# A change to a kernel

A Trainium2 kernel in raw Bass for eight cores. Each change is traced through the code before it is run; then its result is given, and at the end why.

## The inputs

From the reference program:

~~~python
D_MODEL = 1024
BATCH = 8
SEQ = 2048
DEPTH = 1
RET_HEADS = 4
RET_QK_DIM = D_MODEL // RET_HEADS
RET_V_DIM = 2 * RET_QK_DIM
RET_CHUNK = 128
DIFF_HEAD_DIM = 64
DIFF_HEADS = D_MODEL // (2 * DIFF_HEAD_DIM)
DIFF_V_DIM = 2 * DIFF_HEAD_DIM
Q_BLOCK = 128
D_FF = 2816
N_BRANCH = 2
N_SUB = 3
N_MOD = 3
EPS = 1e-6
RET_QK_W = RET_HEADS * RET_QK_DIM
RET_V_W = RET_HEADS * RET_V_DIM
DIFF_QK_W = DIFF_HEADS * 2 * DIFF_HEAD_DIM
DIFF_V_W = DIFF_HEADS * DIFF_V_DIM
GATE_W = N_BRANCH * D_MODEL
IN_W = 2 * RET_QK_W + 2 * RET_V_W + 2 * DIFF_QK_W + DIFF_V_W + GATE_W
SPLIT_POINTS = (
    RET_QK_W,
    2 * RET_QK_W,
    2 * RET_QK_W + RET_V_W,
    2 * RET_QK_W + 2 * RET_V_W,
    2 * RET_QK_W + 2 * RET_V_W + DIFF_QK_W,
    2 * RET_QK_W + 2 * RET_V_W + 2 * DIFF_QK_W,
    2 * RET_QK_W + 2 * RET_V_W + 2 * DIFF_QK_W + DIFF_V_W,
)
def setup_inputs(seed: int = 0) -> dict:
    key = jax.random.key(seed)
    ks = jax.random.split(key, 18)
    L, D, F = DEPTH, D_MODEL, D_FF
    nrm = lambda k, shape, fan_in: jax.random.normal(k, shape, jnp.float32) * fan_in ** -0.5
    return {
        "x": jax.random.normal(ks[0], (BATCH, SEQ, D), jnp.float32),
        "c": jax.random.normal(ks[1], (BATCH, D), jnp.float32),
        "w_cond": nrm(ks[2], (L, D, N_SUB * N_MOD * D), D),
        "b_cond": 0.01 * jax.random.normal(ks[3], (L, N_SUB * N_MOD * D), jnp.float32),
        "g_norm": 1.0 + 0.02 * jax.random.normal(ks[4], (L, N_SUB, D), jnp.float32),
        "w_ffn1_in": nrm(ks[5], (L, D, 2 * F), D),
        "w_ffn1_out": nrm(ks[6], (L, F, D), F),
        "w_in": nrm(ks[7], (L, D, IN_W), D),
        "w_ret_out": nrm(ks[8], (L, RET_V_W, D), RET_V_W),
        "diff_lambda": 0.1 * jax.random.normal(ks[9], (L, 4, DIFF_HEAD_DIM), jnp.float32),
        "diff_subln": 1.0 + 0.02 * jax.random.normal(ks[10], (L, DIFF_V_DIM), jnp.float32),
        "w_diff_out": nrm(ks[11], (L, DIFF_V_W, D), DIFF_V_W),
        "w_out": nrm(ks[12], (L, D, D), D),
        "w_ffn2_in": nrm(ks[13], (L, D, 2 * F), D),
        "w_ffn2_out": nrm(ks[14], (L, F, D), F),
        "g_final": 1.0 + 0.02 * jax.random.normal(ks[15], (D,), jnp.float32),
    }
~~~

## The kernel

This version passes the check below. Parts that the changes do not touch are left out, as marked.

~~~python
import contextlib
import numpy as np
import ml_dtypes
import concourse.bass as bass
import concourse.mybir as mybir
from concourse.bass_utils import run_bass_kernel_spmd
dt = mybir.dt
AF = mybir.ActivationFunctionType
ALU = mybir.AluOpType
AX = mybir.AxisListType
F32, BF16 = dt.float32, dt.bfloat16
D = 1024
S = 2048
# ... lines 14 to 16 left out
NB = S // 512
# ... lines 18 to 53 left out
def wA_free(eng, s, k):
# ... lines 55 to 59 left out
    elif k < 10:
        eng.wait_ge(s.r_pj, 48 * (k - 6) + 47)
    elif k < 14:
# ... lines 63 to 65 left out
def wB_free(eng, s, k):
# ... lines 67 to 71 left out
    elif k < 9:
        eng.wait_ge(s.r_pj, 48 * (k - 5) + 48)
    elif k < 17:
        eng.wait_ge(s.d_pj, 12 * (k - 9) + 12)
    elif k < 21:
# ... lines 77 to 79 left out
def tsl(tb, n=512):
# ... lines 81 to 152 left out
def pe_mod0(pe, t, s):
    pe.wait_ge(s.cact, 1)
    for g in range(2):
        pe.wait_ge(s.wM[g], 16)
        w = t.wM[g][:, :].rearrange("p (k c) -> p k c", k=KC)
        for fc in range(KC):
            col = g * 8 + fc
            for kc in range(KC):
                i = pe.matmul(t.ps[7][:, col:col + 1], lhsT=w[:, kc, fc * 128:(fc + 1) * 128],
                              rhs=t.c_bf[:, kc:kc + 1], start=kc == 0, stop=kc == KC - 1)
    i.then_inc(s.mod_w, 1)
def pe_mod_half(pe, t, s, n):
    g, half = divmod(n, 2)
    g += 2
    pe.wait_ge(s.wC, 16 * (n + 1))
    if n == 0:
        pe.wait_ge(s.mod, 1)
    elif n == 2:
        pe.wait_ge(s.mod, 3)
    w = t.wC[:, :].rearrange("p (k c) -> p k c", k=KC)
    for f4 in range(4):
        col = g * 8 + half * 4 + f4
        for kc in range(KC):
            i = pe.matmul(t.ps[7][:, col:col + 1], lhsT=w[:, kc, f4 * 128:(f4 + 1) * 128],
                          rhs=t.c_bf[:, kc:kc + 1], start=kc == 0, stop=kc == KC - 1)
    i.then_inc(s.wC_done, 1)
def pool_mod_half(pool, d, t, s, n):
    g, half = divmod(n, 2)
    g += 2
    if n:
        pool.wait_ge(s.wC_done, n)
    src = d.wcond[:, g * D + half * 512:g * D + (half + 1) * 512]
    pool.dma_start(out=t.wC[:, :].rearrange("p (k c) -> p k c", k=KC), in_=rows(src, KC)).then_inc(s.wC, 16)
def dve_gs(dve, t, s, i):
    c0 = i * 24
    dve.scalar_tensor_tensor(out=t.gs[:, i * 8:i * 8 + 8], in0=t.modT[:, c0 + 8:c0 + 16], scalar=1.0,
                             in1=t.gnorm[:, i * 8:i * 8 + 8], op0=ALU.add, op1=ALU.mult).then_inc(s.mod, 1)
def dve_gate(dve, t, s, i):
    c0 = i * 24
    dve.tensor_scalar(out=t.gatef[:, i * 8:i * 8 + 8], in0=t.modT[:, c0 + 16:c0 + 24],
                      scalar1=1.0 if i == 1 else 0.5, scalar2=None, op0=ALU.mult).then_inc(s.mod, 1)
def dve_mod0(dve, t, s):
    dve.wait_ge(s.mod_w, 1)
    dve.wait_ge(s.const0, 3 * 16)
    dve.tensor_tensor(out=t.modT[:, 0:16], in0=t.ps[7][:, 0:16], in1=t.bcond[:, 0:16], op=ALU.add).then_inc(s.mod, 1)
    dve.wait_ge(s.mod, 1)
    dve_gs(dve, t, s, 0)
    dve.wait_ge(s.mod, 2)
def dve_mod_gate0(dve, t, s):
    dve.wait_ge(s.wC_done, 2)
    dve.tensor_tensor(out=t.modT[:, 16:24], in0=t.ps[7][:, 16:24], in1=t.bcond[:, 16:24], op=ALU.add).then_inc(s.mod, 1)
    dve.wait_ge(s.mod, 3)
    dve_gate(dve, t, s, 0)
    dve.wait_ge(s.mod, 4)
def dve_mod12(dve, t, s):
    dve.wait_ge(s.wC_done, 14)
    dve.tensor_tensor(out=t.modT[:, 24:72], in0=t.ps[7][:, 24:72], in1=t.bcond[:, 24:72], op=ALU.add).then_inc(s.mod, 1)
    dve.wait_ge(s.mod, 5)
    for i in (1, 2):
        dve_gs(dve, t, s, i)
        dve_gate(dve, t, s, i)
    dve.wait_ge(s.mod, 9)
DC_ORDER = [0, 1, 2, 3, 5, 6, 7, 4]
def norm_chunk(i, j):
    return DC_ORDER[j] if i == 2 else j
def x_ready(eng, s, i, tb, j):
    if i == 0:
        eng.wait_ge(s.x_act if j < 4 else s.x_dve, 4 * tb + 4)
    elif i == 2:
        eng.wait_ge(s.m_res, 8 * (25 + 2 * tb) + j + 1)
    else:
        eng.wait_ge(s.f_res[0 if i == 1 else 2], NOUT - 32 + tb * 8 + j + 1)
def stat_bank(t, i, tb):
    if i == 0:
        return t.ps[6 if tb % 2 == 0 else 3]
    return t.ps[4 if i == 2 and tb < 2 else 7]
def rstd_of(t, i, tb):
    return t.rstd0[tb] if i == 0 else t.rstd[tb % 2]
# ... lines 231 to 237 stand in the diff
def pool_norm_sum(pool, t, s, i, tb):
    for j in range(1, 8):
        n = 8 * tb + j
        pool.wait_ge(s.n_sq[i], n + 1)
        if j == 1 and tb:
            pool.wait_ge(s.n_mm[i], tb)
        if j > 1:
# ... lines 245 to 267 stand in the diff
                   bias=t.eps[:, 0:1]).then_inc(s.n_sd[i], 1)
def dve_norm_rstd(dve, t, s, i, tb):
    dve.wait_ge(s.n_sd[i], tb + 1)
    r = rstd_of(t, i, tb)
    dve.reciprocal(out=r[:, :], in_=r[:, :]).then_inc(s.n_rs[i], 1)
    dve.wait_ge(s.n_rs[i], tb + 1)
def dve_norm_x(dve, t, s, i, tb, dc):
    n = tb * KC + dc
    x = t.xT[:, dc, tsl(tb)]
    if i == 3:
        dve.scalar_tensor_tensor(out=x, in0=x, scalar=t.gfin[:, dc:dc + 1], in1=rstd_of(t, i, tb)[:, :],
                                 op0=ALU.mult, op1=ALU.mult).then_inc(s.nT[i], 1)
        return
    if n >= 2:
        dve.wait_ge(s.nA[i], n - 1)
    dve.scalar_tensor_tensor(out=t.ntmp[n % 2][:, :], in0=x, scalar=t.gs[:, i * 8 + dc:i * 8 + dc + 1],
                             in1=rstd_of(t, i, tb)[:, :], op0=ALU.mult, op1=ALU.mult).then_inc(s.nT[i], 1)
def act_norm_h(act, t, s, i, tb, dc):
    n = tb * KC + dc
    act.wait_ge(s.nT[i], n + 1)
    act.activation(out=t.hT[:, dc, tsl(tb)], in_=t.ntmp[n % 2][:, :], func=AF.Identity,
                   bias=t.modT[:, i * 24 + dc:i * 24 + dc + 1]).then_inc(s.nA[i], 1)
OUT_BANK = [4 + m % 3 for m in range(128)] + [(2, 3, 6, 4, 5)[m % 5] for m in range(32)]
OUT_PREV = [max([q for q in range(m) if OUT_BANK[q] == OUT_BANK[m]], default=None) for m in range(NOUT)]
def pool_ffn_in(pool, d, t, s, i, c):
    wi = d.wf_in[0 if i == 0 else 1]
    f0, fw = FG[c]
    ka = A_FFN[i] + c
    wA_free(pool, s, ka)
    for part in range(2):
        v = t.wA[ka % 2][:, part * KC * fw:(part + 1) * KC * fw].rearrange("p (k c) -> p k c", k=KC)
        pool.dma_start(out=v, in_=rows(wi[:, part * DFF + f0:part * DFF + f0 + fw], KC)).then_inc(s.wA[ka % 2], 16)
def pool_ffn_out(pool, d, t, s, i, c):
    wo = d.wf_out[0 if i == 0 else 1]
    f0, fw = FG[c]
    kb = B_FFN[i] + c
    wB_free(pool, s, kb)
    v = t.wB[kb % 2][:, 0:NF[c] * D].rearrange("p (k c) -> p k c", k=NF[c])
    pool.dma_start(out=v, in_=rows(wo[f0:f0 + fw, :], NF[c])).then_inc(s.wB[kb % 2], 16)
def pool_ffn1(pool, d, t, s):
    pool_ffn_in(pool, d, t, s, 0, 2)
    for c in range(1, 6):
        pool_mod_half(pool, d, t, s, 3 * c - 2)
        if c < 5:
            pool_mod_half(pool, d, t, s, 3 * c - 1)
            if c + 2 < 6:
                pool_ffn_in(pool, d, t, s, 0, c + 2)
            pool_mod_half(pool, d, t, s, 3 * c)
            if c + 1 < 6:
                pool_ffn_out(pool, d, t, s, 0, c + 1)
        if c == 4:
# ... lines 319 to 326 stand in the diff
    for tb in range(3):
        pool_norm_sum(pool, t, s, 2, tb)
    pool_ffn_in(pool, d, t, s, 2, 1)
    pool_ffn_out(pool, d, t, s, 2, 1)
    pool_norm_sum(pool, t, s, 2, 3)
def pool_ffn2(pool, d, t, s):
# ... lines 333 to 340 stand in the diff
    wa, wb = (t.wA[ka % 2][:, q * KC * fw:(q + 1) * KC * fw].rearrange("p (k c) -> p k c", k=KC) for q in range(2))
    if tb == 0:
        pe.wait_ge(s.wA[ka % 2], landed(A_PARTS, ka))
    if c == 0:
        pe.wait_ge(s.nA[i], (tb + 1) * KC)
    if i == 2 and c == 0 and tb == 0:
        pe.wait_ge(s.m_res, 256)
    for ft in range(nf):
        n = PAIR0[c, tb] + ft
        pa, pb = t.ps[n % 2], t.ps[2 + n % 2]
        if n >= 2:
            pe.wait_ge(s.f_silu[i], n - 1)
        for kc in range(KC):
            a = pe.matmul(pa[:, :], lhsT=wa[:, kc, ft * 128:(ft + 1) * 128], rhs=t.hT[:, kc, tsl(tb)],
                          start=kc == 0, stop=kc == KC - 1)
        a.then_inc(s.f_pa[i], 1)
        if n >= 2:
            pe.wait_ge(s.f_act[i], n - 1)
        for kc in range(KC):
            b = pe.matmul(pb[:, :], lhsT=wb[:, kc, ft * 128:(ft + 1) * 128], rhs=t.hT[:, kc, tsl(tb)],
                          start=kc == 0, stop=kc == KC - 1)
        b.then_inc(s.f_pb[i], 1)
def pe_ffn_out(pe, t, s, i, chunks, tb, dc):
    c = chunks[0]
    m = 32 * c + tb * KC + dc
    if tb == 0 and dc == 0:
        for q in chunks:
            kb = B_FFN[i] + q
            pe.wait_ge(s.wB[kb % 2], landed(B_PARTS, kb))
    if dc == 0:
        pe.wait_ge(s.f_act[i], PAIR0[chunks[-1], tb] + NF[chunks[-1]])
    if m >= 128 and OUT_BANK[m] < 4 and m < 133:
        pe.wait_ge(s.f_act[i], NPAIR)
    elif OUT_PREV[m] is not None:
        pe.wait_ge(s.f_res[i], OUT_PREV[m] + 1)
    po = t.ps[OUT_BANK[m]]
    terms = [(q, ft) for q in chunks for ft in range(NF[q])]
    for q, ft in terms:
        wo = t.wB[(B_FFN[i] + q) % 2][:, 0:NF[q] * D].rearrange("p (k c) -> p k c", k=NF[q])
        o = pe.matmul(po[:, :], lhsT=wo[:, ft, dc * 128:(dc + 1) * 128], rhs=t.actb[q % 2][:, ft, tsl(tb)],
                      start=(q, ft) == terms[0], stop=(q, ft) == terms[-1])
    o.then_inc(s.f_po[i], 1)
# ... lines 383 to 389 stand in the diff
        if 1 <= c < 5 and tb == 3:
            for m in range(32):
                pe_ffn_out(pe, t, s, i, (c - 1,), m // 8, m % 8)
                if i == 0 and m == 15:
                    pe_mod_half(pe, t, s, 3 * c - 1)
def act_ffn_in(act, t, s, i, c, tb):
    for ft in range(NF[c]):
        n = PAIR0[c, tb] + ft
        act.wait_ge(s.f_pa[i], n + 1)
        if n >= 2:
            act.wait_ge(s.f_act[i], n - 1)
        act.activation(out=t.sa[n % 2][:, :], in_=t.ps[n % 2][:, :], func=AF.Silu).then_inc(s.f_silu[i], 1)
def dve_ffn_in(dve, t, s, i, c, tb):
    for ft in range(NF[c]):
        n = PAIR0[c, tb] + ft
        dve.wait_ge(s.f_pb[i], n + 1)
        dve.wait_ge(s.f_silu[i], n + 1)
        if c >= 2 and tb == 0 and ft == 0:
            dve.wait_ge(s.f_po[i], ffn_out_end(c - 2))
        dve.tensor_tensor(out=t.actb[c % 2][:, ft, tsl(tb)], in0=t.ps[2 + n % 2][:, :], in1=t.sa[n % 2][:, :],
                          op=ALU.mult).then_inc(s.f_act[i], 1)
def dve_ffn_res(dve, t, s, i, m):
    dc, tb = m % 8, m // 8 % 4
    if m % 32 == 0 and m:
        dve.wait_ge(s.f_res[i], m)
    dve.wait_ge(s.f_po[i], m + 1)
    dve.scalar_tensor_tensor(out=t.xT[:, dc, tsl(tb)], in0=t.ps[OUT_BANK[m]][:, :],
                             scalar=t.gatef[:, i * 8 + dc:i * 8 + dc + 1], in1=t.xT[:, dc, tsl(tb)], op0=ALU.mult,
                             op1=ALU.add).then_inc(s.f_res[i], 1)
def dve_ffn_body(dve, t, s, i):
    for c, tb in SEG[1:]:
        if i == 2 and (c, tb) in ((1, 1), (0, 2)):
            dve_norm_block(dve, t, s, 2, 2 if c else 3)
        dve_ffn_in(dve, t, s, i, c, tb)
        if i == 0 and (c, tb) == (0, 1):
            dve_norm_block(dve, t, s, 0, 2)
        if i == 0 and (c, tb) == (1, 0):
            dve_norm_block(dve, t, s, 0, 3)
        if 1 <= c < 5 and tb == 3:
            if i == 0 and c == 1:
                dve_mod_gate0(dve, t, s)
            for m in range(32 * (c - 1), 32 * c):
                dve_ffn_res(dve, t, s, i, m)
def act_ffn_body(act, t, s, i):
    for c, tb in SEG[1:]:
        if i == 2 and (c, tb) in ((1, 1), (0, 2)):
            act_norm_block(act, t, s, 2, 2 if c else 3)
            if c:
                act_norm_sd(act, t, s, 2, 3)
        act_ffn_in(act, t, s, i, c, tb)
        if i == 0 and (c, tb) == (0, 1):
            act_norm_block(act, t, s, 0, 2)
        if i == 0 and (c, tb) == (1, 0):
            act_norm_block(act, t, s, 0, 3)
        if i == 2 and (c, tb) == (0, 1):
            act_norm_squares(act, t, s, 2, 3)
            act_norm_sd(act, t, s, 2, 2)
def pe_ffn_last(pe, t, s, i):
# ... lines 448 to 455 stand in the diff
    for dc8 in range(32):
        tb, dc = divmod(dc8, KC)
        if i == 0 and tb and dc >= 4:
# ... lines 459 to 465 stand in the diff
def dve_ffn_last(dve, t, s, i):
    for dc8 in range(32):
        tb, dc = divmod(dc8, KC)
        dve_ffn_res(dve, t, s, i, 128 + dc8)
        if tb and dc == 2:
            dve_norm_rstd(dve, t, s, i + 1, tb - 1)
        if tb and 3 <= dc < 7:
            dve_norm_x(dve, t, s, i + 1, tb - 1, 2 * (dc - 3))
            dve_norm_x(dve, t, s, i + 1, tb - 1, 2 * (dc - 3) + 1)
        if i == 2 and tb >= 2 and dc >= 4:
            dve_out_tile(dve, t, s, 4 * (tb - 2) + dc - 4)
def act_norm_last(act, t, s, i):
    act_norm_sd(act, t, s, i, 3)
    for dc in range(KC):
        act_norm_h(act, t, s, i, 3, dc)
def dve_norm_block(dve, t, s, i, tb):
    if i or tb >= 2:
        dve_norm_rstd(dve, t, s, i, tb)
    for dc in range(KC):
        dve_norm_x(dve, t, s, i, tb, dc)
def act_norm_block(act, t, s, i, tb):
    for dc in range(KC):
        act_norm_h(act, t, s, i, tb, dc)
def act_norm_squares(act, t, s, i, tb):
    for j in range(KC):
        act_norm_sq(act, t, s, i, tb, j)
def pe_start(pe, t, s):
    pe.wait_ge(s.id32, 16)
    for tb in range(NB):
        pe_x_tiles(pe, t, s, tb)
        for j in range(KC):
            if j == 0 and tb >= 2:
                pe.wait_ge(s.n_sd[0], tb - 1)
            elif j == 0 and tb == 0:
                pe.wait_ge(s.ones, 3)
            pe.wait_ge(s.n_sq[0], 8 * tb + j + 1)
            pe.matmul(stat_bank(t, 0, tb)[:, :], lhsT=t.ones32[:, :], rhs=t.sq[j % 2][:, :], start=j == 0,
                      stop=j == KC - 1).then_inc(s.n_mm[0], 1)
    pe_mod0(pe, t, s)
    pe_ffn_in(pe, t, s, 0, 0, 0)
def act_start(act, t, s):
    for tb in range(NB):
        act_x_tiles(act, t, s, tb)
        if tb == 0:
            act.wait_ge(s.const0, 3 * 16)
            act.activation(out=t.c_bf[:, :], in_=t.c_sb[:, :], func=AF.Silu).then_inc(s.cact, 1)
            act.wait_ge(s.ones, 3)
        else:
            act_norm_sd0(act, t, s, tb - 1)
        for j in range(KC):
            n = 8 * tb + j
            x_ready(act, s, 0, tb, j)
            if n >= 2:
                act.wait_ge(s.n_mm[0], n - 1)
            act.activation(out=t.sq[j % 2][:, :], in_=t.xT[:, j, tsl(tb)], func=AF.Square).then_inc(s.n_sq[0], 1)
    act_norm_sd0(act, t, s, 3)
    act.wait_ge(s.mod, 1)
    act_norm_block(act, t, s, 0, 0)
    act_norm_block(act, t, s, 0, 1)
    act_ffn_in(act, t, s, 0, 0, 0)
def act_norm_sd0(act, t, s, tb):
    act.wait_ge(s.n_mm[0], 8 * (tb + 1))
    act.activation(out=rstd_of(t, 0, tb)[:, :], in_=stat_bank(t, 0, tb)[:, :], func=AF.Sqrt, scale=1.0 / D,
                   bias=t.eps[:, 0:1]).then_inc(s.n_sd[0], 1)
def dve_start(dve, t, s):
    dve.memset(t.ones32[:, :], 1.0).then_inc(s.ones, 1)
    dve.memset(t.nhalf[:, :], -0.5).then_inc(s.ones, 1)
    dve.memset(t.eps[:, :], EPS).then_inc(s.ones, 1)
    for tb in range(NB):
        dve_x_tiles(dve, t, s, tb)
        if tb >= 2:
            dve_norm_rstd(dve, t, s, 0, tb - 2)
    dve_mod0(dve, t, s)
    dve_norm_block(dve, t, s, 0, 0)
    dve_norm_block(dve, t, s, 0, 1)
    dve_ffn_in(dve, t, s, 0, 0, 0)
RQ = [q for q in range(64) if q % 16 != 15]
R_UPD = [sum(1 for x in RQ if x < q) for q in range(65)]
# ... lines 544 to 550 left out
R_EVAC = _evac_counts()
def r_wait_proj(eng, s, p):
    e, n = R_EVAC[p]
    eng.wait_ge(s.r_ea if e == "act" else s.r_ed, n)
def pool_ret_in(pool, d, t, s, h):
    ka = A_RET + h
    wA_free(pool, s, ka)
    off = 0
    for o, n in ((O_RQ + h * 256, 256), (O_RK + h * 256, 256), (O_RV + h * 512, 512)):
        v = t.wA[ka % 2][:, off:off + KC * n].rearrange("p (k c) -> p k c", k=KC)
        pool.dma_start(out=v, in_=rows(d.win[:, o:o + n], KC)).then_inc(s.wA[ka % 2], 16)
        off += KC * n
def pool_ret_gate(pool, d, t, s, h):
    src = rows(d.win[:, O_RG + h * 512:O_RG + (h + 1) * 512], KC)
    if h == 0:
        pool.wait_ge(s.wC_done, 14)
        pool.dma_start(out=t.wC[:, :].rearrange("p (k c) -> p k c", k=KC), in_=src).then_inc(s.wC, 16)
        return
    kb = B_RET + h - 1
    wB_free(pool, s, kb)
    pool.dma_start(out=t.wB[kb % 2][:, :].rearrange("p (k c) -> p k c", k=KC), in_=src).then_inc(s.wB[kb % 2], 16)
def pool_ret(pool, d, t, s):
    for q in range(64):
        h = q // 16
        if q % 16 == 0:
            if h == 0:
                pool.wait_ge(s.f_po[0], NOUT)
            else:
                pool.wait_ge(s.r_R, 4 * 15 * h)
            pool.memset(t.r_R32[:, :, :], 0.0).then_inc(s.r_zero, 1)
            if h < 3:
                pool_ret_gate(pool, d, t, s, h + 1)
            if 1 <= h < 3:
                pool_ret_in(pool, d, t, s, h + 1)
        pool.wait_ge(s.r_var, q + 1)
        if q >= 2:
            pool.wait_ge(s.r_nbf, q - 1)
        pool.tensor_tensor(out=t.r_mv[q % 2][:, 3:4], in0=t.r_mv[q % 2][:, 2:3], in1=t.nhalf[:, 0:1],
                           op=ALU.pow).then_inc(s.r_pow, 1)
def pe_ret_proj(pe, t, s, q, parts=(0, 1, 2)):
    b, c = divmod(q, 4)
    h, tb = divmod(b, 4)
    ka, kb = A_RET + h, B_RET + h - 1
    wA, wB = t.wA[ka % 2], t.wC if h == 0 else t.wB[kb % 2]
    wq = wA[:, 0:2048].rearrange("p (k c) -> p k c", k=KC)
    wk = wA[:, 2048:4096].rearrange("p (k c) -> p k c", k=KC)
    wv = wA[:, 4096:8192].rearrange("p (k c) -> p k c", k=KC)
    wg = wB[:, :].rearrange("p (k c) -> p k c", k=KC)
    tok = slice(tb * 512 + c * 128, tb * 512 + (c + 1) * 128)
    for part in parts:
        p = 3 * q + part
        if h == 0 and c == 0 and part == 0:
            pe.wait_ge(s.nA[1], 8 * (tb + 1))
        if q % 16 == 0 and part == 0:
            pe.wait_ge(s.wA[ka % 2], landed(A_PARTS, ka))
        if q % 16 == 0 and part == 2:
            if h == 0:
                pe.wait_ge(s.wC, 16 * 15)
            else:
                pe.wait_ge(s.wB[kb % 2], landed(B_PARTS, kb))
        if p >= 2:
            r_wait_proj(pe, s, p - 2)
        w, cc = (wq, c) if c < 2 else (wk, c - 2)
        for kc in range(KC):
            if part == 0:
                i = pe.matmul(t.ps[p % 2][:, :], lhsT=w[:, kc, cc * 128:(cc + 1) * 128], rhs=t.hT[:, kc, tsl(tb)],
                              start=kc == 0, stop=kc == KC - 1)
            else:
                i = pe.matmul(t.ps[p % 2][:, :], lhsT=t.hT[:, kc, tok], rhs=(wv if part == 1 else wg)[:, kc, :],
                              start=kc == 0, stop=kc == KC - 1)
        i.then_inc(s.r_pj, 1)
def pe_ret_tg(pe, t, s, q):
    pe.wait_ge(s.r_gtd, q + 1)
    if q >= 1:
        pe.wait_ge(s.r_gst, q)
    for e4 in range(4):
        i = pe.transpose(out=t.psT7[:, e4 * 128:(e4 + 1) * 128], in_=t.r_gtd[q % 2][:, e4 * 128:(e4 + 1) * 128],
                         identity=t.idb[:, :])
    i.then_inc(s.r_tg, 1)
# ... lines 630 to 636 stand in the diff
    for q in range(64):
        b, c = divmod(q, 4)
        bi, cs, n = b % 2, slice(c * 128, (c + 1) * 128), q % 16
        qT, kT, v = t.r_qT[bi], t.r_kT[bi], t.r_v[bi]
        if c == 0:
            r_wait_proj(pe, s, 3 * (q + 1))
            r_wait_proj(pe, s, 3 * (q + 3))
        if q >= 1:
            pe.wait_ge(s.r_PT, q)
        for dq in range(2):
            i = pe.matmul(t.ps[2][:, 0:128], lhsT=kT[:, dq, cs], rhs=qT[:, dq, cs], start=dq == 0, stop=dq == 1)
        i.then_inc(s.r_qk, 1)
        if n != 15:
            if R_UPD[q] >= 1:
                pe.wait_ge(s.r_k2, R_UPD[q])
            for dq in range(2):
                i = pe.transpose(out=t.psT6[:, dq * 128:(dq + 1) * 128], in_=kT[:, dq, cs], identity=t.idb[:, :])
            i.then_inc(s.r_kt, 1)
        if q + 4 < 64:
            pe_ret_proj(pe, t, s, q + 4)
        pe.wait_ge(s.r_PT, q + 1)
        if q >= 1:
            pe.wait_ge(s.r_osb, q)
        r_wait_proj(pe, s, 3 * q + 1)
        i = pe.matmul(t.ps[3][:, :], lhsT=t.r_PT[q % 2][:, :], rhs=v[:, c, :], start=True, stop=n == 0)
        if n > 0:
            pe.wait_ge(s.r_R, 4 * R_UPD[q])
            for dq in range(2):
                i = pe.matmul(t.ps[3][:, :], lhsT=qT[:, dq, cs], rhs=t.r_Rbf[:, dq, :], start=False, stop=dq == 1)
        i.then_inc(s.r_o, 1)
        if n != 15:
            pe.wait_ge(s.r_k2, R_UPD[q] + 1)
            if n == 0 and q:
                pe.wait_ge(s.r_R, 4 * R_UPD[q])
            for dq in range(2):
                i = pe.matmul(t.ps[4 + dq][:, :], lhsT=t.r_k2[R_UPD[q] % 2][:, dq * 128:(dq + 1) * 128], rhs=v[:, c, :],
                              start=True, stop=True)
            i.then_inc(s.r_kv, 1)
        if q >= 3:
            pe_ret_tg(pe, t, s, q - 3)
    pe_ret_tg(pe, t, s, 61)
    pe_ret_tg(pe, t, s, 62)
    pe_ret_tg(pe, t, s, 63)
def act_ret_proj(act, t, s, q):
    b, c = divmod(q, 4)
    bi, p = b % 2, 3 * q
    if c < 2:
        act.wait_ge(s.r_pj, p + 1)
        act.activation(out=t.r_qT[bi][:, c, :], in_=t.ps[p % 2][:, :], func=AF.Copy).then_inc(s.r_ea, 1)
    act.wait_ge(s.r_pj, p + 2)
    act.activation(out=t.r_v[bi][:, c, :], in_=t.ps[(p + 1) % 2][:, :], func=AF.Copy).then_inc(s.r_ea, 1)
    act.wait_ge(s.r_pj, p + 3)
    if q >= 8:
        act.wait_ge(s.r_gtd, q - 7)
    act.activation(out=t.r_sg[bi][:, c, :], in_=t.ps[p % 2][:, :], func=AF.Silu).then_inc(s.r_ea, 1)
def act_ret_e2(act, t, s, q):
    j, m = q % 2, t.r_mv[q % 2]
    act.wait_ge(s.r_nm, q + 1)
    if q >= 2:
        act.wait_ge(s.r_gtd, q - 1)
    act.activation(out=t.r_nbf[j][:, :], in_=t.r_osb[j][:, :], func=AF.Identity, scale=m[:, 3:4],
                   bias=m[:, 4:5]).then_inc(s.r_nbf, 1)
def act_ret_tg(act, t, s, q):
    b, c = divmod(q, 4)
    act.wait_ge(s.r_tg, q + 1)
    if c == 0 and b >= 2:
        act.wait_ge(s.rsp[b % 2], 32 * (b // 2))
    act.activation(out=t.r_gst[b % 2][:, :, c * 128:(c + 1) * 128],
                   in_=t.psT7[:, 0:512].rearrange("p (a b) -> p a b", a=4), func=AF.Copy).then_inc(s.r_gst, 1)
def act_ret(act, t, s):
    for q in range(4):
        act_ret_proj(act, t, s, q)
    for q in range(64):
        n = q % 16
        if n != 15:
            u = R_UPD[q]
            act.wait_ge(s.r_kt, u + 1)
            if u >= 2:
                act.wait_ge(s.r_kv, u - 1)
# ... lines 716 to 735 left out
def dve_ret_kT(dve, t, s, q):
    b, c = divmod(q, 4)
# ... lines 738 to 743 left out
def dve_ret_e2(dve, t, s, q):
    b, c = divmod(q, 4)
# ... lines 746 to 797 left out
def sp_ret(sp, d, t, s):
    for b in range(16):
        h, tb = divmod(b, 4)
# ... lines 801 to 804 left out
UNITS = [(qb, kt) for qb in range(NB) for kt in range(4 * qb + 4)]
NU = len(UNITS)
LAG = 2
QB_LAST = [UNITS.index((qb, 4 * qb + 3)) for qb in range(NB)]
PROJ_AT = (2, 6, 9, 12, 14, 17, 20, 23, 26, 29, 32, 35)
ACC = 130
def bank7_uses():
    out = [("g", 0, i) for i in (3, 7, 11)]
    for g in range(7 * NU):
        h, u = divmod(g, NU)
# ... lines 815 to 817 left out
def epi_at(g):
    h, u = divmod(g - LAG, NU)
# ... lines 820 to 827 left out
def pool_diff(pool, d, t, s):
# ... lines 829 to 840 left out
    for h in range(8):
# ... lines 842 to 845 left out
        for qb in range(NB):
# ... lines 847 to 857 left out
def sp_diff(sp, d, t, s):
# ... lines 859 to 861 left out
    for h in range(8):
        for qb in range(NB):
# ... lines 864 to 903 left out
def pe_diff_scores(pe, t, s, g):
    h, u = divmod(g, NU)
# ... lines 906 to 918 left out
def pe_diff_pv(pe, t, s, g):
    h, u = divmod(g, NU)
# ... lines 921 to 932 left out
def pe_diff(pe, t, s):
# ... lines 934 to 941 left out
    for g in range(8 * NU + LAG + 1):
        h, u = divmod(g, NU)
# ... lines 944 to 963 left out
def dve_diff_evac(dve, t, s, h, i):
# ... lines 965 to 970 left out
    elif i % 2:
# ... lines 972 to 977 left out
def dve_diff_epi1(dve, t, s, e):
    h, qb = divmod(e, 4)
# ... lines 980 to 1006 left out
def dve_diff(dve, t, s):
# ... lines 1008 to 1014 left out
    for g in range(8 * NU + LAG + 1):
        h, u = divmod(g, NU)
# ... lines 1017 to 1022 left out
def m_after_products(pe, s, k, bank):
    yc, what = divmod(bank, 4)
    if what < 2:
        pe.wait_ge(s.m_s, 2 * (2 * k + yc) + what + 1)
    else:
        pe.wait_ge(s.m_t if what == 2 else s.m_u, 2 * k + yc + 1)
def m_after_out(pe, s, k, bank):
    pe.wait_ge(s.m_res, 8 * k + DC_ORDER.index(bank) + 1)
def m_bank_free(pe, s, k, bank):
    if k % 8 == 1:
        m_after_products(pe, s, k - 1, bank)
    elif k:
        m_after_out(pe, s, k - 1 if k % 8 == 0 else k - 2, bank)
def pool_merge_load(pool, d, t, s, qd):
    ka, kb, c0 = A_MRG + qd, B_MRG + qd, qd * 256
    wA_free(pool, s, ka)
    if qd == 1:
        pool.wait_ge(s.d_pv, 8 * NU)
    off = 0
    for src, k in ((d.wro[:, c0:c0 + 256], 16), (d.wdo[:, c0:c0 + 256], 8),
                   (d.win[:, O_G0 + c0:O_G0 + c0 + 256], 8)):
        v = t.wA[ka % 2][:, off:off + k * 256].rearrange("p (k c) -> p k c", k=k)
        pool.dma_start(out=v, in_=rows(src, k)).then_inc(s.wA[ka % 2], 16)
        off += k * 256
    wB_free(pool, s, kb)
    v = t.wB[kb % 2][:, 0:2048].rearrange("p (k c) -> p k c", k=8)
    pool.dma_start(out=v, in_=rows(d.win[:, O_G1 + c0:O_G1 + c0 + 256], 8)).then_inc(s.wB[kb % 2], 16)
    v = t.wB[kb % 2][:, 2048:4096].rearrange("p (k c) -> p k c", k=2)
    pool.dma_start(out=v, in_=rows(d.wout[c0:c0 + 256, :], 2)).then_inc(s.wB[kb % 2], 16)
def pool_merge(pool, d, t, s):
    for qd in range(1, 4):
        pool_merge_load(pool, d, t, s, qd)
def sp_merge(sp, d, t, s):
    sp.wait_ge(s.rsp[0], 32 * 8)
    sp.wait_ge(s.rsp[1], 32 * 8)
    sp.wait_ge(s.dsp[0], 16 * 4)
    sp.wait_ge(s.dsp[1], 16 * 4)
    sp.wait_ge(s.d_nrm, 8 * NB)
    for k in range(32):
        if k >= 2:
            sp.wait_ge(s.m_pd, 2 * (k - 1))
        sp.dma_start(out=t.m_gin[k % 2][:, :, :], in_=d.ret_sp[k % 8]).then_inc(s.m_gi[k % 2], 16)
        sp.dma_start(out=t.m_din[k % 2][:, :, :], in_=d.diff_sp[k % 8]).then_inc(s.m_di[k % 2], 16)
def m_weights(t, qd):
    wA, wB = t.wA[(A_MRG + qd) % 2], t.wB[(B_MRG + qd) % 2]
    return (wA[:, 0:4096].rearrange("p (k c) -> p k c", k=16), wA[:, 4096:6144].rearrange("p (k c) -> p k c", k=8),
            wA[:, 6144:8192].rearrange("p (k c) -> p k c", k=8), wB[:, 0:2048].rearrange("p (k c) -> p k c", k=8),
            wB[:, 2048:4096].rearrange("p (k c) -> p k c", k=2))
def pe_merge_out(pe, t, s, k, behind_products):
    wou = m_weights(t, k // 8)[4]
    pe.wait_ge(s.m_y, 2 * k + 2)
    for dc in DC_ORDER:
        if behind_products and dc == 4 and k in (27, 29):
            pe.wait_ge(s.n_sd[2], (k - 27) // 2 + 1)
        elif behind_products:
            m_after_products(pe, s, k + 1, dc)
        else:
            m_after_out(pe, s, k - 1, dc)
        for yc in range(2):
            i = pe.matmul(t.ps[dc][:, 0:TB], lhsT=wou[:, yc, dc * 128:(dc + 1) * 128], rhs=t.m_yT[k % 2][:, yc, :],
                          start=yc == 0, stop=yc == 1)
        i.then_inc(s.m_po, 1)
def pe_merge(pe, t, s):
    pe.wait_ge(s.d_oall, 8 * NB)
    for k in range(32):
        qd, tb = divmod(k, 8)
        wro, wdo, wg0, wg1, wou = m_weights(t, qd)
        if tb == 0:
            if k:
                pe_merge_out(pe, t, s, k - 1, False)
            pe.wait_ge(s.wA[(A_MRG + qd) % 2], landed(A_PARTS, A_MRG + qd))
            pe.wait_ge(s.wB[(B_MRG + qd) % 2], landed(B_PARTS, B_MRG + qd))
        for yc in range(2):
            ys = slice(yc * 128, (yc + 1) * 128)
            for g, w in enumerate((wg0, wg1)):
                m_bank_free(pe, s, k, 4 * yc + g)
                for kc in range(8):
                    i = pe.matmul(t.ps[4 * yc + g][:, 0:TB], lhsT=w[:, kc, ys], rhs=t.hT[:, kc, tsl(tb, TB)],
                                  start=kc == 0, stop=kc == 7)
                i.then_inc(s.m_pg, 1)
            m_bank_free(pe, s, k, 4 * yc + 2)
            if yc == 0:
                pe.wait_ge(s.m_gi[k % 2], 16 * (k // 2 + 1))
                pe.wait_ge(s.m_di[k % 2], 16 * (k // 2 + 1))
            for kc in range(16):
                i = pe.matmul(t.ps[4 * yc + 2][:, 0:TB], lhsT=wro[:, kc, ys], rhs=t.m_gin[k % 2][:, kc, :],
                              start=kc == 0, stop=kc == 15)
            i.then_inc(s.m_pr, 1)
            m_bank_free(pe, s, k, 4 * yc + 3)
            for kc in range(8):
                i = pe.matmul(t.ps[4 * yc + 3][:, 0:TB], lhsT=wdo[:, kc, ys], rhs=t.m_din[k % 2][:, kc, :],
# ... lines 1114 to 1120 stand in the diff
def act_merge(act, t, s):
    act.wait_ge(s.d_nrm, 8 * NB)
    act.wait_ge(s.dsp[0], 16 * 4)
    act.wait_ge(s.dsp[1], 16 * 4)
    for k in range(32):
        for yc in range(2):
            n = 2 * k + yc
            for g in range(2):
                act.wait_ge(s.m_pg, 2 * n + g + 1)
                if n >= 2 and g == 0:
                    act.wait_ge(s.m_u, n - 1)
                dst = (t.m_s0, t.m_s1)[g][n % 2]
                act.activation(out=dst[:, :], in_=t.ps[4 * yc + g][:, 0:TB], func=AF.Sigmoid).then_inc(s.m_s, 1)
        if k in (28, 30):
            act_norm_sd(act, t, s, 2, (k - 28) // 2)
        if k == 30:
            act_norm_block(act, t, s, 2, 0)
        if k in (26, 28, 30):
            act_norm_squares(act, t, s, 2, (k - 26) // 2)
def dve_merge_out(dve, t, s, k):
    tb = k % 8
    if k >= 8:
        dve.wait_ge(s.m_res, 8 * (k - 8) + 8)
    for j, dc in enumerate(DC_ORDER):
        dve.wait_ge(s.m_po, 8 * k + j + 1)
        dve.scalar_tensor_tensor(out=t.xT[:, dc, tsl(tb, TB)], in0=t.ps[dc][:, 0:TB],
                                 scalar=t.gatef[:, 8 + dc:8 + dc + 1], in1=t.xT[:, dc, tsl(tb, TB)], op0=ALU.mult,
                                 op1=ALU.add).then_inc(s.m_res, 1)
def dve_merge(dve, t, s):
    for k in range(32):
        tb = k % 8
        if tb == 0 and k:
            dve_merge_out(dve, t, s, k - 1)
        for yc in range(2):
            n = 2 * k + yc
            dve.wait_ge(s.m_pr, n + 1)
            dve.wait_ge(s.m_s, 2 * n + 1)
            if n >= 2:
                dve.wait_ge(s.m_y, n - 1)
            dve.tensor_tensor(out=t.m_t[n % 2][:, :], in0=t.ps[4 * yc + 2][:, 0:TB], in1=t.m_s0[n % 2][:, :],
                              op=ALU.mult).then_inc(s.m_t, 1)
            dve.wait_ge(s.m_pd, n + 1)
            dve.wait_ge(s.m_s, 2 * n + 2)
            dve.tensor_tensor(out=t.m_uq[n % 2][:, :], in0=t.ps[4 * yc + 3][:, 0:TB], in1=t.m_s1[n % 2][:, :],
                              op=ALU.mult).then_inc(s.m_u, 1)
            dve.wait_ge(s.m_u, n + 1)
            dve.wait_ge(s.m_t, n + 1)
            if k >= 2 and yc == 0:
                dve.wait_ge(s.m_po, 8 * (k - 1))
            dve.tensor_tensor(out=t.m_yT[k % 2][:, yc, :], in0=t.m_t[n % 2][:, :], in1=t.m_uq[n % 2][:, :],
                              op=ALU.add).then_inc(s.m_y, 1)
        if tb > 0:
            dve_merge_out(dve, t, s, k - 1)
        if k == 29:
            dve_norm_block(dve, t, s, 2, 0)
    dve_merge_out(dve, t, s, 31)
def pe_ffn2_first(pe, t, s):
    pe_ffn_in(pe, t, s, 2, 0, 0)
def act_ffn2_first(act, t, s):
    act_norm_block(act, t, s, 2, 1)
    act_ffn_in(act, t, s, 2, 0, 0)
def dve_ffn2_first(dve, t, s):
    dve_norm_block(dve, t, s, 2, 1)
    dve_ffn_in(dve, t, s, 2, 0, 0)
def out_banks(t, k):
    return (t.ps[0], t.ps[1]) if k < 8 else tuple(t.ps[2 * ((k - 8) % 3) + half] for half in range(2))
def out_slot(k):
    return k % 2 if k < 8 else 2 + k % 4
def out_free(eng, s, k):
    if 2 <= k < 8:
        eng.wait_ge(s.o_dma[k % 2], 16 * (k // 2))
    elif k >= 12:
        eng.wait_ge(s.o_dma[2 + k % 4], 16)
def pe_out_tile(pe, t, s, k):
    tb, c = divmod(k, 4)
    pe.wait_ge(s.nT[3], 8 * (tb + 1))
    if k >= 8:
        pe.wait_ge(s.f_res[2], NOUT)
    back = 1 if k < 9 else 3
    for half in range(2):
        if k >= 1 and not 9 <= k < 11:
            pe.wait_ge(s.o_act if half == 0 else s.o_dve, k - back + 1)
        for j in range(4):
            i = pe.transpose(out=out_banks(t, k)[half][:, j * 128:(j + 1) * 128],
                             in_=t.xT[:, half * 4 + j, k * 128:(k + 1) * 128], identity=t.id32[:, :])
        i.then_inc(s.o_tr, 1)
def act_out_tile(act, t, s, k):
    act.wait_ge(s.o_tr, 2 * k + 1)
    out_free(act, s, k)
    act.activation(out=t.ost[out_slot(k)][:, 0:512], in_=out_banks(t, k)[0][:, :], func=AF.Copy).then_inc(s.o_act, 1)
def dve_out_tile(dve, t, s, k):
    dve.wait_ge(s.o_tr, 2 * k + 2)
# ... lines 1213 to 1219 stand in the diff
    act_norm_sd(act, t, s, 3, 3)
    for k in range(8, NT):
        act_out_tile(act, t, s, k)
def dve_end(dve, t, s):
    dve_norm_rstd(dve, t, s, 3, 3)
    for dc in range(KC):
        dve_norm_x(dve, t, s, 3, 3, dc)
        if dc in (1, 4):
            dve_out_tile(dve, t, s, 8 + dc // 4)
    for k in range(10, NT):
        dve_out_tile(dve, t, s, k)
def sp_final(sp, d, t, s):
    for k in range(NT):
        sp.wait_ge(s.o_act, k + 1)
        sp.wait_ge(s.o_dve, k + 1)
        sp.dma_start(out=d.out[k * 128:(k + 1) * 128, :], in_=t.ost[out_slot(k)][:, :]).then_inc(s.o_dma[out_slot(k)], 16)
    for slot in range(6):
        sp.wait_ge(s.o_dma[slot], 16 * (4 if slot < 2 else 2))
def pe_program(pe, d, t, s):
    pe_start(pe, t, s)
    pe_ffn_body(pe, t, s, 0)
    pe_ffn_last(pe, t, s, 0)
    pe_ret(pe, t, s)
    pe_diff(pe, t, s)
    pe_merge(pe, t, s)
    pe_ffn2_first(pe, t, s)
    pe_ffn_body(pe, t, s, 2)
    pe_ffn_last(pe, t, s, 2)
    pe_end(pe, t, s)
def act_program(act, d, t, s):
    act_start(act, t, s)
    act_ffn_body(act, t, s, 0)
    act_lambda(act, t, s)
    act.wait_ge(s.mod, 5)
    act_ffn_last(act, t, s, 0)
    act_norm_last(act, t, s, 1)
    act_ret(act, t, s)
    act_diff(act, t, s)
    act_merge(act, t, s)
    act_ffn2_first(act, t, s)
    act_ffn_body(act, t, s, 2)
    act_ffn_last(act, t, s, 2)
    act_end(act, t, s)
def dve_program(dve, d, t, s):
    dve_start(dve, t, s)
    dve_ffn_body(dve, t, s, 0)
    dve_lambda(dve, t, s)
    dve_mod12(dve, t, s)
    dve_ffn_last(dve, t, s, 0)
    dve_neglam(dve, t, s)
    dve_norm_block(dve, t, s, 1, 3)
    dve_ret(dve, t, s)
    dve_diff(dve, t, s)
    dve_merge(dve, t, s)
    dve_ffn2_first(dve, t, s)
    dve_ffn_body(dve, t, s, 2)
    dve_ffn_last(dve, t, s, 2)
    dve_end(dve, t, s)
def pool_program(pool, d, t, s):
    pool_setup(pool, d, t, s)
    pool_ffn1(pool, d, t, s)
    pool_ret(pool, d, t, s)
    pool_diff(pool, d, t, s)
    pool_merge(pool, d, t, s)
    pool_ffn2_first(pool, d, t, s)
    pool_ffn2(pool, d, t, s)
def sp_program(sp, d, t, s):
    sp_setup(sp, d, t, s)
    sp_ret(sp, d, t, s)
    sp_diff(sp, d, t, s)
    sp_merge(sp, d, t, s)
    sp_final(sp, d, t, s)
def dram(nc):
    d = Bag()
    def din(name, shape, dtype=F32):
        return nc.dram_tensor(name, list(shape), dtype, kind="ExternalInput").ap()
    d.x = din("x", [S, D])
    d.c = din("c", [128, KC])
    d.wcond = din("w_cond", [D, 9 * D])
# ... lines 1299 to 1320 left out
def memory(nc):
# ... lines 1322 to 1332 left out
    t.ones32 = al("ones32", [128, 128], F32)
# ... lines 1334 to 1361 left out
    t.sq = [f(f"sq{k}", [128, 512], F32) for k in range(2)]
    t.nacc = f("nacc", [128, 512], F32)
# ... lines 1364 to 1412 left out
def semaphores(nc, es):
# ... lines 1414 to 1424 left out
    s.n_sq, s.n_add, s.n_mm, s.n_sd, s.n_rs = ([one(f"{n}{i}") for i in range(4)] for n in ("n_sq", "n_add", "n_mm", "n_sd", "n_rs"))
# ... lines 1426 to 1434 left out
    s.m_pg, s.m_pr, s.m_pd, s.m_s, s.m_t, s.m_u, s.m_y, s.m_po, s.m_res = (one(n) for n in ("m_pg", "m_pr", "m_pd", "m_s", "m_t", "m_u", "m_y", "m_po", "m_res"))
# ... lines 1436 to 1522 left out
~~~

## The check

Each version is built for the chip and then run in the instruction-level simulator with its race detector on. The run must end, and the outputs must be finite and agree with the reference within bounds. A version can fail by a data race, a semaphore race, a deadlock, NaN or inf, wrong values, a read of memory that it has not written, or a refusal by the build. The simulator fills memory that was never written with NaN and refuses most reads of bytes that still belong to an earlier tile. The race detector takes semaphore waits and drains, with what follows from them, as order. Queue order serves between TensorE's matmuls and transposes, except in the row-tile case below; on another engine it does not order a compute instruction's write after an earlier compute instruction's read, whatever the distance. It also counts as data races, when nothing orders them, two engines on one PSUM bank and 32-partition quadrant, reads included; two matmuls from different row tiles of one tiling mode into one bank and quadrant; and two Pool instructions in which different Q7 cores both read or both write the same 16 partitions, the cores being counted from each operand's start partition. A wait on an engine's compute instruction covers its earlier compute instructions. Most reads of SBUF or PSUM bytes last written under another tensor's name are refused, padding included.

## Change 1, to the kernel above

~~~diff
--- before.py
+++ after.py
@@ -231,7 +231,9 @@
 def act_norm_sq(act, t, s, i, tb, j):
     n = 8 * tb + j
     x_ready(act, s, i, tb, j)
-    if n >= 2:
+    if n >= 2 and i != 2:
+        act.wait_ge(s.n_mm[i], n - 1)
+    elif n >= 2:
         b, q = divmod(n - 2, 8)
         act.wait_ge(s.n_add[i], 7 * b + max(q, 1))
     act.activation(out=t.sq[n % 2][:, :], in_=t.xT[:, norm_chunk(i, j), tsl(tb)], func=AF.Square).then_inc(s.n_sq[i], 1)
@@ -245,23 +247,27 @@
             pool.wait_ge(s.n_add[i], 7 * tb + j - 1)
         pool.tensor_tensor(out=t.nacc[:, :], in0=t.sq[0][:, :] if j == 1 else t.nacc[:, :], in1=t.sq[n % 2][:, :],
                            op=ALU.add).then_inc(s.n_add[i], 1)
-def pe_norm_mm(pe, t, s, i, tb):
-    if i == 2:
-        if tb < 2:
-            m_after_products(pe, s, 28 + 2 * tb, 4)
-        elif tb == 2:
-            pe.wait_ge(s.m_res, 256)
-        else:
-            pe.wait_ge(s.n_sd[2], 3)
-    elif tb:
+def pe_norm_mm(pe, t, s, tb):
+    if tb < 2:
+        m_after_products(pe, s, 28 + 2 * tb, 4)
+    elif tb == 2:
+        pe.wait_ge(s.m_res, 256)
+    else:
+        pe.wait_ge(s.n_sd[2], 3)
+    pe.wait_ge(s.n_add[2], 7 * (tb + 1))
+    pe.matmul(stat_bank(t, 2, tb)[:, :], lhsT=t.ones32[:, :], rhs=t.nacc[:, :], start=True,
+              stop=True).then_inc(s.n_mm[2], 1)
+def pe_norm_part(pe, t, s, i, n):
+    tb, j = divmod(n, 8)
+    if j == 0 and tb:
         pe.wait_ge(s.n_sd[i], tb)
-    elif i == 1:
+    elif n == 0 and i == 1:
         pe.wait_ge(s.mod, 5)
-    pe.wait_ge(s.n_add[i], 7 * (tb + 1))
-    pe.matmul(stat_bank(t, i, tb)[:, :], lhsT=t.ones32[:, :], rhs=t.nacc[:, :], start=True,
-              stop=True).then_inc(s.n_mm[i], 1)
+    pe.wait_ge(s.n_sq[i], n + 1)
+    pe.matmul(stat_bank(t, i, tb)[:, :], lhsT=t.ones32[:, :], rhs=t.sq[n % 2][:, :], start=j == 0,
+              stop=j == 7).then_inc(s.n_mm[i], 1)
 def act_norm_sd(act, t, s, i, tb):
-    act.wait_ge(s.n_mm[i], tb + 1)
+    act.wait_ge(s.n_mm[i], tb + 1 if i == 2 else 8 * (tb + 1))
     if tb >= 2:
         act.wait_ge(s.nT[i], 8 * (tb - 1))
     act.activation(out=rstd_of(t, i, tb)[:, :], in_=stat_bank(t, i, tb)[:, :], func=AF.Sqrt, scale=1.0 / D,
@@ -319,8 +325,6 @@
             pool_ret_in(pool, d, t, s, 0)
     pool_ret_gate(pool, d, t, s, 0)
     pool_ret_in(pool, d, t, s, 1)
-    for tb in range(NB):
-        pool_norm_sum(pool, t, s, 1, tb)
 def pool_ffn2_first(pool, d, t, s):
     pool_ffn_in(pool, d, t, s, 2, 0)
     pool_ffn_out(pool, d, t, s, 2, 0)
@@ -333,8 +337,6 @@
     for c in range(2, 6):
         pool_ffn_in(pool, d, t, s, 2, c)
         pool_ffn_out(pool, d, t, s, 2, c)
-    for tb in range(NB):
-        pool_norm_sum(pool, t, s, 3, tb)
 def pe_ffn_in(pe, t, s, i, c, tb):
     nf, fw = NF[c], FG[c][1]
     ka = A_FFN[i] + c
@@ -383,7 +385,7 @@
 def pe_ffn_body(pe, t, s, i):
     for c, tb in SEG[1:]:
         if i == 2 and (c, tb) in ((1, 0), (1, 1)):
-            pe_norm_mm(pe, t, s, 2, 2 + tb)
+            pe_norm_mm(pe, t, s, 2 + tb)
         pe_ffn_in(pe, t, s, i, c, tb)
         if i == 0 and c and tb % 2 == 0:
             pe_mod_half(pe, t, s, 3 * (c - 1) + tb // 2)
@@ -448,8 +450,8 @@
     for dc8 in range(32):
         tb, dc = divmod(dc8, KC)
         pe_ffn_out(pe, t, s, i, (4, 5), tb, dc)
-        if tb and dc == 2:
-            pe_norm_mm(pe, t, s, i + 1, tb - 1)
+        if dc8 >= 2:
+            pe_norm_part(pe, t, s, i + 1, dc8 - 2)
         if i == 2 and tb >= 2 and 3 <= dc < 7:
             pe_out_tile(pe, t, s, 4 * (tb - 2) + dc - 3)
 def act_ffn_last(act, t, s, i):
@@ -459,7 +461,7 @@
             act_norm_h(act, t, s, 1, tb - 1, 2 * (dc - 4))
             act_norm_h(act, t, s, 1, tb - 1, 2 * (dc - 4) + 1)
         act_norm_sq(act, t, s, i + 1, tb, dc)
-        if tb and dc == 2:
+        if tb and dc == 1:
             act_norm_sd(act, t, s, i + 1, tb - 1)
         if i == 2 and tb >= 2 and dc >= 4:
             act_out_tile(act, t, s, 4 * (tb - 2) + dc - 4)
@@ -630,7 +632,8 @@
 def pe_ret(pe, t, s):
     pe.wait_ge(s.const_b, 32)
     pe_ret_proj(pe, t, s, 0, (0, 1))
-    pe_norm_mm(pe, t, s, 1, 3)
+    pe_norm_part(pe, t, s, 1, 30)
+    pe_norm_part(pe, t, s, 1, 31)
     pe_ret_proj(pe, t, s, 0, (2,))
     for q in range(1, 4):
         pe_ret_proj(pe, t, s, q)
@@ -1114,7 +1117,7 @@
                               start=kc == 0, stop=kc == 7)
             i.then_inc(s.m_pd, 1)
         if k in (28, 30):
-            pe_norm_mm(pe, t, s, 2, (k - 28) // 2)
+            pe_norm_mm(pe, t, s, (k - 28) // 2)
         if tb > 0:
             pe_merge_out(pe, t, s, k - 1, True)
     pe_merge_out(pe, t, s, 31, False)
@@ -1213,7 +1216,8 @@
     out_free(dve, s, k)
     dve.tensor_copy(out=t.ost[out_slot(k)][:, 512:1024], in_=out_banks(t, k)[1][:, :]).then_inc(s.o_dve, 1)
 def pe_end(pe, t, s):
-    pe_norm_mm(pe, t, s, 3, 3)
+    pe_norm_part(pe, t, s, 3, 30)
+    pe_norm_part(pe, t, s, 3, 31)
     for k in range(8, NT):
         pe_out_tile(pe, t, s, k)
 def act_end(act, t, s):
~~~

### Trace

1. Hunks in order.
 - `act_norm_sq`: for `i != 2` the reuse wait on `sq` becomes `n_mm[i] >= n - 1`.
 - `pe_norm_mm`: now only for norm 2, with `n_add[2]` and `nacc`.
 - `pe_norm_part`: new. It adds one of eight fp32 matmuls of `ones32` by `sq[n % 2]` into `stat_bank` (bank 7 for norms 1 and 3).
 - `act_norm_sd`: waits `8 * (tb + 1)` unless `i == 2`.
 - `pool_ffn1` and `pool_ffn2`: lose `pool_norm_sum` for norms 1 and 3.
 - `pe_ffn_body` and `pe_merge`: call signatures only.
 - `pe_ffn_last`: part `dc8 - 2` in every trip from 2.
 - `act_ffn_last`: `act_norm_sd` moves from `dc == 2` to `dc == 1`.
 - `pe_ret` and `pe_end`: parts 30 and 31.

2. Ring of `sq`. Part n reads `sq[n % 2]` after `n_sq >= n + 1`. The square n overwrites what part n-2 read, and `act.wait_ge(s.n_mm[i], n - 1)` counts parts 0 to n-2. For n=2 the wait is 1, for n=17 it is 16, for n=31 it is 30. Read-after-write and write-after-read both hold.

3. Ring between norms. Squares 0 and 1 have no wait. Before norm 1 the last reader was PE in norm 0, and `act_norm_sd0(act, t, s, 3)` waited for `n_mm[0] >= 32`. Before norm 2, ACT has passed `n_mm[1] >= 32` in `act_norm_last`. Before norm 3 the last reader was Pool; `act_norm_sd(2, 3)` waited `n_mm[2] >= 4`, behind PE's `n_add[2] >= 28`. Ordered in all three.

4. Does the block boundary deadlock? Take norm 1, tb=1. At dc8=9 PE issues output 9 and then part 7, which needs square 7. At dc8=10 part 8 waits `n_sd >= 1`. ACT at dc=1 does square 9, needing `n_mm >= 8` (part 7) and `f_res >= 128 + 10`; both come from PE work at or before dc8=9. Then `act_norm_sd(.., 0)` waits `n_mm >= 8` and releases part 8. At the old place, dc=2, square 10 would first have needed part 8, a cycle; the move to `dc == 1` removes it. tb=3 gives the same with part 24, square 25 and `n_mm >= 24`; there `nT >= 8` was met in the trips of tb=1.

5. The rest of a block. DVE at dc=2 does residual 10, then `dve_norm_rstd`, which waits for the `n_sd` that ACT gave at dc=1. DVE at dc=3 makes `norm_x` 0 and 1; ACT at dc=4 runs `act_norm_h` 0 and 1, then square 12, which needs part 10. Part 10 is issued at dc8=12 and needs only square 10, done before those `h` calls. Part 12 (dc8=14) waits for square 12, behind `h` 0 and 1. Part 13 (dc8=15) waits for square 13 behind `h` 2 and 3, whose `norm_x` DVE made at dc=4. Each PE wait looks at least two trips back, so no loop forms.

6. Norm 3 with output tiles. In tb=2, dc=4, PE does output 20, part 18, then `pe_out_tile(1)`, waiting `o_act >= 1`. ACT's tile 0 stands after square 20, which needs `n_mm >= 19`, that is part 18, already issued ahead. For the last, PE at dc8=30 runs part 28 before tile 7, which needs `o_act >= 7`; ACT's tile 6 follows square 30, which needs `n_mm >= 29`. Part 28 supplies it. DVE's matching tiles have no wait on `nA` for `i == 3`.

7. Bank 7 before the first part. For norm 1, the mod matmuls wrote columns 24:72 and DVE read them; `elif n == 0 and i == 1: pe.wait_ge(s.mod, 5)` orders that read. The first wait now falls at dc8=2, earlier than before. `dve_mod12` runs before `dve_ffn_last` and needs only `wC_done >= 14`, given in `pe_ffn_body`, so it is reachable.

8. For norm 3, n=0 has no bank wait of its own. Is ACT's last read of bank 7 (`act_norm_sd(2, 3)`) ordered? Part 0 waits `n_sq[3] >= 1`, given by an ACT instruction after that read in the same queue, and a wait on an engine's compute instruction covers its earlier compute instructions. It closes there. Within norms 1 and 3, `n_sd[i] >= tb` guards the next `start`.

9. The open accumulation group. Between parts PE writes banks 2, 3, 6, 4, 5 (`OUT_BANK`), 0 and 1 (output tiles, and `pe_ret_proj` p=0, 1). The PSUM page of the Trainium skill says that `first_mm` clears bits only in the bank it writes and its quadrants, so those starts leave bank 7 alone. `start=j == 0` clears once per block, and eight squares are summed over 1024 rows, the same sum that `nacc` gave. Both operands are fp32, K=128, N=512: one full bank.

10. Tails. In `pe_ret`, parts 30 and 31 need squares 30 and 31, which need `n_mm` 29 and 30, parts 28 and 29 at dc8=30 and 31. `pe_ret_proj` parts 0 and 1 before them need `nA[1] >= 8` and the `wA` load issued earlier by Pool. ACT's `act_norm_last` waits 32 and gets it. `pe_end` is alike, followed by tile 8, which needs `nT[3] >= 24`, done in the tb=3 trips.

11. Removed Pool waits. Pool leaves `pool_ffn1` without `n_sq[1]`. Its next act is `pool.wait_ge(s.f_po[0], NOUT)` and the memset of `r_R32`. Could `r_R32` share bytes with a norm buffer? The layout lines are left out. In the passing version nothing held Pool for PE's read of `nacc`, its own last read of `sq[1]`, or the last block's `ntmp` and `rstd`, so an overlap there would have raced already. Only `sq[0]` is left as a conceivable overlap, and no printed line shows one. At the end of `pool_ffn2` nothing follows.

12. `nacc` is now first written in norm 2 by Pool at j=1, from `sq[0]` and `sq[1]`, before `in0=t.nacc` at j=2, which waits `n_add`. `pe_norm_mm` callers all pass the four new arguments. In-place `norm_x` of norm 3 overwrites `xT` only after `n_rs`, behind ACT's squares and `n_sd`.

13. No fault was found. The riskiest access is part 8·tb writing bank 7 while `act_norm_sd` must read it first; `pe.wait_ge(s.n_sd[i], tb)` with the move to `dc == 1` closes race and deadlock together. The remaining doubt is the unprinted layout around `r_R32`. The forecast is that the check will pass.

Verdict before the run: it passes the check (chance of passing: 88 in 100).

### Result

The version passed the check. It also gave the right result on a Trainium2 chip.

## Why change 1 passed

A near version deadlocked:

~~~text
DeadlockException: Deadlock detected!
simulate(): machine quiescent with 5 timeline(s) still parked — deadlock:
  Core 0: PE waits for ACT, ACT waits for PE.
  Core 0: PE is stuck at I-3303 (EventSemaphore, just before kernel.py:267): n_sd1 (Sem150) is 0 and must be >= 1. ACT I-19003 (Activation, kernel.py:273) would add 1, but comes 3 instructions after I-19000, where ACT is stuck; 3 more instructions would add to it.
  Core 0: ACT is stuck at I-19000 (EventSemaphore, just before kernel.py:239): n_mm1 (Sem146) is 8 and must be >= 9. PE I-3305 (Matmult, kernel.py:267) would add 1, but comes 2 instructions after I-3303, where PE is stuck; 23 more instructions would add to it.
[cut]
~~~

From that version to this one:

~~~diff
--- before.py
+++ after.py
@@ -462,5 +462,5 @@
             act_norm_h(act, t, s, 1, tb - 1, 2 * (dc - 4) + 1)
         act_norm_sq(act, t, s, i + 1, tb, dc)
-        if tb and dc == 2:
+        if tb and dc == 1:
             act_norm_sd(act, t, s, i + 1, tb - 1)
         if i == 2 and tb >= 2 and dc >= 4:
~~~

PE now adds each square into bank 7 as it appears, so the weak spot is the block boundary. Part 8 opens the next sum in the same bank and must wait for ACT's read of the last one: `pe.wait_ge(s.n_sd[i], tb)`. ACT in turn may write square 10 only after part 8: `act.wait_ge(s.n_mm[i], n - 1)`, here 9. That comes from the two-slot ring `t.sq[n % 2]`.

The rule, from the code: ACT must issue `act_norm_sd` of a finished block before the first square that needs a part of the next block. Square 9 needs 8, the whole of block 0. With `if tb and dc == 1:` the read follows square 9, raises `n_sd1`, and part 8 can go.

The near version's only difference is `dc == 2`, which puts square 10 ahead of the read. Its message names both sides: PE at I-3303 with `n_sd1` 0, needing 1; ACT at I-19000 with `n_mm1` 8, needing 9. The increment ACT owes, I-19003, stands 3 instructions behind its own wait, and the one PE owes, I-3305, stands 2 behind. Norm 3 uses the same lines; the message shows only norm 1.

The trace in hindsight. The forecast was right, and step 4 decided it: it found the cycle at the old `dc == 2` that the near version's message shows.

Step 5 says "Each PE wait looks at least two trips back". Part 8, issued at dc8=10, waits for `n_sd` that ACT gives at dc8=9, one trip back; output tile 1 waits for ACT's tile 0 in the same trip.

Step 11 says "Only `sq[0]` is left". Block 2's `rstd[0]` is another: Pool's removed wait for square 31 also covered its last reads, since `h` 6 and 7 precede that square on ACT.

Step 11 rests on left-out layout lines. The detector's pass settles that no overlap there raced in the simulator, and the chip gave the right result.

To carry over. When a sum moves to an engine that accumulates through a two-slot ring in one PSUM bank, check at each block boundary that the reader's evacuation is issued before its first ring wait that needs the next block's first matmul.
